# A change to a kernel

A Trainium2 kernel in raw Bass. Each change is traced through the code before it is run; then its result is given, and at the end why.

## The inputs

From the reference program:

~~~python
D_MODEL = 2048
BATCH = 1
SEQ = 256
DEPTH = 1
MIX_WIDTH = D_MODEL
GROUP_WIDTH = MIX_WIDTH // 4
HEAD_DIM = 128
N_HEADS_PER_MIXER = GROUP_WIDTH // HEAD_DIM
CHUNK = 128
SHORT_CONV = 3
CONFORMER_CONV = 31
POOL_WINDOWS = (2, 4, 8, 16)
POOL_GROUP = GROUP_WIDTH // len(POOL_WINDOWS)
D_FF = ((8 * D_MODEL // 3 + 255) // 256) * 256
PLE_DIM = 256
EPS = 1e-6
A_COLS = 2 * GROUP_WIDTH
B_COLS = 3 * GROUP_WIDTH
C_COLS = 2 * GROUP_WIDTH
D_COLS = GROUP_WIDTH
IN_COLS = A_COLS + B_COLS + C_COLS + D_COLS
N_MIXERS = 4
N_SWA = (DEPTH + 3) // N_MIXERS
N_RWKV = (DEPTH + 2) // N_MIXERS
N_MLSTM = (DEPTH + 1) // N_MIXERS
N_FOX = DEPTH // N_MIXERS
SWA_HEAD_DIM = 64
SWA_HEADS = D_MODEL // SWA_HEAD_DIM
SWA_KV_HEADS = SWA_HEADS // 8
SWA_GROUP = SWA_HEADS // SWA_KV_HEADS
SWA_WIDTH = SWA_HEADS * SWA_HEAD_DIM
SWA_KV_WIDTH = SWA_KV_HEADS * SWA_HEAD_DIM
SWA_IN = 2 * SWA_WIDTH + 2 * SWA_KV_WIDTH
SWA_WINDOW = 128
SWA_BLOCK = 128
REL_BUCKETS = 32
RWKV_N_MIX = 6
def setup_inputs(seed=0):
    out = dict(first_inputs(seed))
    for name, value in second_inputs(seed + 1).items():
        if name != "x":
            out[name + "_2"] = value
    return out
def setup_inputs(seed=0):
    import zlib
    import numpy as np
    out = dict(_drawn_inputs(seed))
    spreads = {}
    factors = {'sgu_ln_g': 5.931,
     'sgu_ln_b': 8.0,
     'sgu_b': 4.144,
     'cf_conv_b': 4.358,
     'cf_ln_g': 3.477,
     'cf_ln_b': 8.0,
     'norm_ple_g': 7.846,
     'rel_bias_2': 2.821,
     'swa_norm_2': 4.48,
     'swa_q_gain_2': 8.0,
     'swa_k_gain_2': 8.0,
     'swa_sinks_2': 32.509}
    for name, (base, spread) in spreads.items():
        noise = np.random.default_rng([zlib.crc32(name.encode()), seed]).standard_normal(out[name].shape)
        drawn = base * np.exp(spread * noise) if base else spread * noise
        out[name] = __import__('jax').numpy.asarray(drawn.astype(out[name].dtype))
    for name, factor in factors.items():
        out[name] = (out[name] * factor).astype(out[name].dtype)
    return out
~~~

## The kernel

This version passes the check below. Parts that the changes do not touch are left out, as marked.

~~~python
import numpy as np
from contextlib import ExitStack
import concourse.bass as bass
import concourse.mybir as mybir
F32 = mybir.dt.float32
F32R = mybir.dt.float32r
ALU = mybir.AluOpType
ACT = mybir.ActivationFunctionType
AX = mybir.AxisListType.X
P = 128
D = 2048
S = 256
T = S // P
CW = 512
NG = D // CW
KT = D // P
CK = 2
EPS = 1e-6
RAW = 8
SPL = 4
TAPS = 31
WINDOWS = (2, 4, 8, 16)
HD = 64
HG = 8
MASKED = -1e30
IN_ORDER = (6, 5, 2, 4, 3, 7, 1, 0)
U_G, U_A, U_H, U_CG, U_BG, U_D, U_V, U_U = range(8)
OUT_ROWS = (4, 6, 12, 14, 0, 2, 8, 10)
SWA_ORDER = (4, 0, 1, 2, 3, 5, 6, 7, 8)
UNITS = [(8, e) for e in "adadaaaa"]
UNITS += [(1, "a")] * 4
UNITS += [(8, "d")] * 4
FFN_UNIT = len(UNITS)
for _round in range(3):
    _pairs = 4 if _round < 2 else 3
    UNITS += [(8, "a"), (8, "d")] * _pairs
    UNITS += [(2 * _pairs, "d")] * 4
PLE_UNIT = len(UNITS)
UNITS += [(8, "a")] * 4
SWA_UNIT = len(UNITS)
UNITS += [(8, "a")] * 9
SO_UNIT = len(UNITS)
UNITS += [(8, "d")] * 4
START = [sum(n for n, _ in UNITS[:u]) for u in range(len(UNITS) + 1)]
PROJ_UNIT, OUT_UNIT = 8, 12
HALVES = "d" + "xx" * 4 + "d" + "dx" + "aa" + "aa" + "dd" + "aa" + "xx" + "dd" + "aa" + "xx"
H_MIX, H_X, H_VEC, H_INIT, H_HC, H_SC, H_BG, H_PZ, H_PO, H_CB, H_CN, H_OA = 0, 1, 9, 10, 12, 14, 16, 18, 20, 22, 24, 26
H_FFN = len(HALVES)
HALVES += "xx"
H_HID = len(HALVES)
HALVES += "xx" * 3
H_PLE = len(HALVES)
HALVES += "xx"
H_SWA = len(HALVES)
HALVES += "xx"
H_Q, H_PT, H_PV = {}, {}, {}
for _g in range(5):
    if _g == 0:
        H_Q[0] = len(HALVES)
        HALVES += "aa"
        continue
    q = _g - 1
    H_PT[q, 0] = len(HALVES); HALVES += "aa"
    H_PV[q, 0] = len(HALVES); HALVES += "d"
    H_PT[q, 1] = len(HALVES); HALVES += "aa"
    if _g < 4:
        H_Q[_g] = len(HALVES); HALVES += "aa"
    H_PV[q, 1] = len(HALVES); HALVES += "d"
    H_PT[q, 2] = len(HALVES); HALVES += "aa"
    H_PV[q, 2] = len(HALVES); HALVES += "d"
H_OG = len(HALVES)
HALVES += "xx"
T_FFN, T_HID, T_PLE, T_SWA, T_OG = 0, 3, 11, 14, 17
ROUNDS = ((0, 0, 8, 1), (1, 0, 4, 2), (1, 4, 4, 2))
BUSY = (35, 40, 47, 56, 57, 60, 61, 62, 63)
class Lap:
    def __init__(self, oct=0, a=0, d=0, h=0, turns=0):
        self.oct, self.a, self.d, self.h, self.turns = oct, a, d, h, turns
    @classmethod
    def at(cls, r, j=0):
        return cls(12 * r + 2 * j, 4 * r + j, 8 * r + j, 2 * r, 3 * r + j)
ONCE = Lap()
def bucket_rows():
    n = np.arange(3 * P)
    dist = n - (P - 1)
    valid = (dist >= 0) & (dist < P)
    dd = np.where(valid, dist, 0)
    exact = 16
    large = exact + (np.log(np.maximum(dd, 1).astype(np.float32) / exact) / np.log(P / exact)
                     * (32 - exact)).astype(np.int32)
    bucket = np.where(dd < exact, dd, np.minimum(large, 31))
    rows = np.zeros((33, 3 * P), np.float32)
    rows[bucket[valid], n[valid]] = 1.0
    rows[32, ~valid] = MASKED
    return rows
def pool_counts():
    return np.array([[min(t + 1, w) for w in WINDOWS for t in range(16)]], np.float32)
def build(nc, x, p, norm_mix_g, w_in, sgu_ln_g, sgu_ln_b, sgu_w, sgu_b, sc_conv_w, cf_conv_w,
          cf_conv_b, cf_ln_g, cf_ln_b, pool_w, pool_scale, w_out, norm_ffn_g, w_gate, w_up, w_down,
          norm_ple_g, w_ple_gate, w_ple_proj, final_norm_g, rel_bias, swa_norm, swa_w_in,
          swa_q_gain, swa_k_gain, swa_sinks, swa_w_out, buckets, counts, out, bias_rows):
    def rows(w):
        return w.rearrange("l (k p) n -> p (l k) n", p=P)
    win_v, wout_v, wg_v, wu_v, wd_v = map(rows, (w_in, w_out, w_gate, w_up, w_down))
    wpg_v, wpp_v, swi_v, swo_v = map(rows, (w_ple_gate, w_ple_proj, swa_w_in, swa_w_out))
    x_v = x.rearrange("b (t p) n -> p (b t) n", p=P)
    out_v = out.rearrange("b (t p) n -> p (b t) n", p=P)
    with ExitStack() as ctx:
        def sb(name, shape, dt=F32):
            return ctx.enter_context(nc.sbuf_tensor(name, shape, dt))
        def bank(name):
            return ctx.enter_context(nc.psum_tensor(name, [P, 512], F32))
        def sem(name):
            return ctx.enter_context(nc.semaphore(name))
        w_raw = sb("w_raw", [P, RAW, CK, CW])
        w_hi = sb("w_hi", [P, SPL, CK, CW], F32R)
        w_lo = sb("w_lo", [P, SPL, CK, CW], F32R)
        yh, yl = sb("yh", [P, KT, S], F32R), sb("yl", [P, KT, S], F32R)
        hh, hl = sb("hh", [P, KT, S], F32R), sb("hl", [P, KT, S], F32R)
        resid = sb("resid", [P, T, D])
        wide = sb("wide", [P, T, D])
        big = sb("big", [P, D])
        tile = [sb(f"tile{i}", [P, 1024]) for i in range(8)]
        def tok(i):
            return tile[i][:].rearrange("p (t n) -> p t n", t=T)
        def feat(i):
            return tile[i][:].rearrange("p (k n) -> p k n", k=4)
        ident = sb("ident", [P, P])
        vec = sb("vec", [P, 114])
        cw = sb("cw", [P, TAPS * 4])
        gfs = sb("gfs", [P, KT])
        gqk = sb("gqk", [P, 1])
        sinks = sb("sinks", [P, 32])
        rcount = sb("rcount", [P, 4, 16])
        first16 = sb("first16", [P, 4, 16])
        minus_half = sb("minus_half", [P, 16])
        ssq = sb("ssq", [P, 4, T, NG])
        ssq_x1 = sb("ssq_x1", [P, T])
        ms = sb("ms", [P, 12, 16])
        eps_ms = sb("eps_ms", [P, 12, 16])
        rs = sb("rs", [P, 12, 16])
        rr = sb("rr", [P, T])
        st = sb("st", [P, 8, 6])
        mv = sb("mv", [P, 8, 2])
        cst = sb("cst", [P, T, 6])
        cmv = sb("cmv", [P, T, 2])
        smx = sb("smx", [P, 12, 8])
        negm = sb("negm", [P, 12, 8])
        ssink = sb("ssink", [P, 12, 8])
        ssum = sb("ssum", [P, 12, 8])
        rden = sb("rden", [P, 12, 8])
        V_MIX, V_FFN, V_PLE, V_FIN, V_SWA = 0, 16, 32, 48, 64
        V_CB, V_LG, V_LB, V_SC, V_PS, V_SB, V_Q, V_K = 80, 84, 88, 92, 104, 108, 112, 113
        R_X, R_SGU, R_CONF, R_FFN, R_PLE, R_FIN, R_SWA, R_K, R_Q = range(9)
        acc = [[bank(f"acc{i}{t}") for t in range(T)] for i in range(2)]
        tp = [bank(f"tp{i}") for i in range(2)]
        sp = [bank(f"sp{i}") for i in range(2)]
        x_in = [sem(f"x_in{c}") for c in range(8)]
        mix_in = sem("mix_in")
# ... lines 160 to 193 left out
        expd = sem("expd")
        og_ready = sem("og_ready")
        last_bank = sem("last_bank")
        last_sums = sem("last_sums")
        turned = sem("turned")
        turned_hi = sem("turned_hi")
        turned_lo = sem("turned_lo")
        k_turned = sem("k_turned")
        stored = sem("stored")
        def wait_left(eng, u, lap=ONCE):
            e = UNITS[u][1]
            n = sum(1 for _, o in UNITS[:u + 1] if o == e)
            eng.wait_ge(left[e], n + (lap.a if e == "a" else lap.d))
        def wait_unit(eng, u, lap=ONCE):
            eng.wait_ge(used, START[u + 1] + 8 * lap.oct)
        def taker(h):
            return "a" if HALVES[h] == "a" else "d"
        def wait_half_left(eng, h, lap=ONCE):
            n = sum(1 for i in range(h + 1) if taker(i) == taker(h))
            eng.wait_ge(tp_left[taker(h)], n + (lap.h if taker(h) == "d" else 0))
        def wait_half(eng, h, lap=ONCE):
            eng.wait_ge(tp_ready, h + 1 + lap.h)
        def hi_count(h):
            return sum(1 for i in range(h + 1) if HALVES[i] == "x")
        def bank_of(h):
            return (sp if h in (H_X + 2, H_X + 3, H_X + 6, H_X + 7) else tp)[h % 2]
        def before(h):
            if h in (H_MIX, H_X, H_X + 2, H_X + 3):
                return None
            return h - 4 if H_X + 4 <= h <= H_X + 9 else h - 2
        def half_tile(h):
            return bank_of(h)[:].rearrange("p (k n) -> p k n", k=2)
# ... lines 226 to 246 left out
        TURN = 3
        def conv_operands(lag, f):
            col = 4 * (TAPS - 1 - lag) + f
            return feat(0)[:, f, 0:S - lag], cw[:, col:col + 1], vec[:, V_CB + f:V_CB + f + 1]
# ... lines 251 to 253 left out
            def load(s, view, k, col, lap=ONCE):
                if s >= RAW:
                    sp_.wait_ge(lo_ready, s - RAW + 1 + 8 * lap.oct)
                sp_.dma_start(w_raw[:, s % RAW], view[:, bass.ds(k, CK), bass.ds(col, CW)]).then_inc(
                    raw_in[s % RAW], 16)
# ... lines 259 to 272 left out
            def load_pair(s, col, lap=ONCE):
                for c in range(8):
                    load(s + c, wg_v, CK * c, col, lap)
                for c in range(8):
                    load(s + 8 + c, wu_v, CK * c, col, lap)
# ... lines 278 to 324 left out
            def rsqrt(k, src, n, scale):
                pool.wait_ge(want, k + 1)
                pool.tensor_scalar(eps_ms[:, k, 0:n], src, scale, EPS, ALU.mult, ALU.add).then_inc(eps_done, 1)
                pool.wait_ge(eps_done, k + 1)
                pool.tensor_tensor(rs[:, k, 0:n], eps_ms[:, k, 0:n], minus_half[:, 0:n], ALU.pow).then_inc(got, 1)
# ... lines 330 to 339 left out
            def load_bias(g):
                src = bass.AP(bias_rows.tensor, g * HG * 3 * P, [[1, P], [3 * P, HG], [1, 2 * P]])
                pool.dma_start(big[:].rearrange("p (h n) -> p h n", h=HG), src).then_inc(bias_in, 16)
# ... lines 343 to 354 left out
        def _(act):
            def split(s, lap=ONCE):
                act.wait_ge(raw_in[s % RAW], 16 * (s // RAW + 1) + 16 * lap.oct)
                if s >= SPL:
                    act.wait_ge(used, s - SPL + 1 + 8 * lap.oct)
                act.activation(w_hi[:, s % SPL], w_raw[:, s % RAW], ACT.Copy).then_inc(hi_ready, 1)
            def take(u, dst, func, scale, lap=ONCE):
                wait_unit(act, u, lap)
                for t in range(T):
                    s_ = scale if isinstance(scale, float) else scale[:, t:t + 1]
                    last = act.activation(dst[:, t], acc[u % 2][t][:], func, scale=s_)
                last.then_inc(left["a"], 1)
            def high(h, dst, gains=None, lap=ONCE, halves=2):
                for i in range(halves):
                    wait_half(act, h + i, lap)
                    if gains is None:
                        last = act.activation(dst[:, 2 * i:2 * i + 2], half_tile(h + i), ACT.Copy)
                    else:
                        for k in range(2):
                            last = act.activation(dst[:, 2 * i + k], half_tile(h + i)[:, k], ACT.Copy,
                                                  scale=gains[:, 2 * i + k:2 * i + k + 1])
                    last.then_inc(feat_hi, 1)
            def turned_high(n, dst, gains=None, lap=ONCE, turned_in=TURN):
                act.wait_ge(turned, n + 1 + lap.turns)
                if gains is None:
                    last = act.activation(dst, feat(turned_in), ACT.Copy)
                else:
                    for k in range(4):
                        last = act.activation(dst[:, k], feat(TURN)[:, k], ACT.Copy, scale=gains[:, k:k + 1])
                last.then_inc(turned_hi, 1)
            def ffn_turned_high(j):
                turned_high(T_FFN + j, yh[:, 4 * j:4 * j + 4], vec[:, V_FFN + 4 * j:V_FFN + 4 * j + 4])
            def ple_turned_high(j):
                turned_high(T_PLE + j, yh[:, 4 * j:4 * j + 4], vec[:, V_PLE + 4 * j:V_PLE + 4 * j + 4])
            def swa_turned_high(j):
                turned_high(T_SWA + j, hh[:, 4 * j:4 * j + 4], gfs[:, 4 * j:4 * j + 4])
            def copy(h, dst, scale=1.0):
                for i in range(2):
                    wait_half(act, h + i)
                    act.activation(dst[:, 512 * i:512 * (i + 1)], tp[(h + i) % 2][:], ACT.Copy,
                                   scale=scale).then_inc(tp_left["a"], 1)
            def square(row, j, junk=6):
                if row or j:
                    act.wait_ge(squares, 8 * row + 2 * j)
                for t in range(T):
                    act.activation(tok(junk)[:, t], resid[:, t, CW * j:CW * (j + 1)], ACT.Square,
                                   accum_out=ssq[:, row, t, j:j + 1]).then_inc(squares, 1)
# ... lines 402 to 405 left out
            for u in range(8):
                for c in range(8):
# ... lines 408 to 443 left out
                    if (u, c) == (7, 5):
                        high(H_PO, hh[:, 4:8], vec[:, V_PS:V_PS + 4])
            wide_v = wide[:]
            for j in range(4):
                split(START[PROJ_UNIT + j])
# ... lines 449 to 477 left out
            def pair(s, u, lap, kt=None, first=False, fresh=False):
                for c in range(16):
# ... lines 480 to 489 left out
                    if c == 11:
                        if first:
                            act.wait_ge(got, R_FFN + 1)
                        else:
                            wait_left(act, u - 1, lap)
                        take(u, tok(0), ACT.Silu, rf, lap)
            pair(START[FFN_UNIT], FFN_UNIT, ONCE, first=True)
            with act.Fori(0, 2) as r:
                with act.Fori(0, 3) as j:
                    pair(START[FFN_UNIT + 2], FFN_UNIT + 2, Lap.at(r, j), kt=j * 4)
                for d in range(4):
                    for c in range(8):
                        split(START[FFN_UNIT + 8 + d] + c, Lap.at(r))
                        if (d, c) == (0, 5):
                            high(H_HID, hh[:, 12:16], None, Lap.at(r))
                pair(START[FFN_UNIT + 12], FFN_UNIT + 12, Lap.at(r))
            base = FFN_UNIT + 26
            with act.Fori(0, 2) as j:
                lap = Lap(2 * j, j, j, 0, j)
                for c in range(16):
                    split(START[base] + c, lap)
                    if c == 9:
                        turned_high(T_HID + 6, hh[:, bass.ds(j * 4, 4)], None, lap)
                    if c == 11:
                        wait_left(act, base - 1, lap)
                        take(base, tok(0), ACT.Silu, rf, lap)
            for d in range(4):
                for c in range(6):
                    split(START[base + 4 + d] + c)
                    if (d, c) == (0, 5):
                        high(H_HID + 4, hh[:, 8:12])
                    if d and c == 4:
                        wait_left(act, base + 4 + d - 1)
                        square(2, d - 1)
                    if d >= 2 and c == 1:
                        ple_turned_high(d - 2)
            rp = rs[:, R_PLE]
            for j in range(NG):
                for c in range(8):
                    split(START[PLE_UNIT + j] + c)
                    if (j, c) == (0, 1):
                        ple_turned_high(2)
                    if j == 0 and c == 4:
                        wait_left(act, PLE_UNIT - 1)
                        square(2, 3)
                    if j == 0 and c == 5:
                        high(H_PLE, yh[:, 12:16], vec[:, V_PLE + 12:V_PLE + 16])
                    if j and c == 3:
                        if j == 1:
                            act.wait_ge(got, R_PLE + 1)
                        else:
                            act.wait_ge(x1_ready, j - 1)
                        take(PLE_UNIT + j - 1, tok(0), ACT.Sigmoid, rp)
                    if j and c == 4:
                        act.wait_ge(x1_ready, j)
                        square(3, j - 1)
                    if j >= 2 and c == 1:
                        swa_turned_high(j - 2)
            def exp(g, r):
                n = 3 * g + r
                _, h0, nh, nk = ROUNDS[r]
                act.wait_ge(smax, n + 1)
                sv = tile[(2, 6)[n % 2]][:].rearrange("p (h n) -> p h n", h=nh)
                for i in range(nh):
                    act.activation(sv[:, i], sv[:, i], ACT.Exp, bias=negm[:, n, i:i + 1],
                                   accum_out=ssum[:, n, i:i + 1])
                act.activation(ssink[:, n, 0:nh], ssink[:, n, 0:nh], ACT.Exp).then_inc(expd, 1)
            for v in range(9):
                for c in range(8):
                    split(START[SWA_UNIT + v] + c)
                    if (v, c) == (0, 1):
                        swa_turned_high(2)
                    if (v, c) == (0, 3):
                        act.wait_ge(x1_ready, 3)
                        take(PLE_UNIT + 3, tok(0), ACT.Sigmoid, rp)
                    if (v, c) == (0, 4):
                        act.wait_ge(x1_ready, 4)
                        square(3, 3)
                    if (v, c) == (0, 5):
                        high(H_SWA, hh[:, 12:16], gfs[:, 12:16])
                    if (v, c) in ((0, 7), (1, 0)):
                        t = v
                        act.wait_ge(x1_ready, 5)
                        act.activation(wide[:, t], resid[:, t], ACT.Square,
                                       accum_out=ssq_x1[:, t:t + 1]).then_inc(squares, 1)
                    if (v, c) == (1, 3):
                        act.wait_ge(prod, 2)
                        take(SWA_UNIT, tok(0), ACT.Copy, rr)
                    if c == 0 and 3 <= v <= 6:
                        copy(H_Q[v - 3], tile[4], gqk[:, 0:1])
                    if c == 1 and v >= 7:
                        turned_high(T_OG + v - 7, yh[:, 4 * (v - 7):4 * (v - 7) + 4], turned_in=5)
                    if c == 2 and 4 <= v <= 7:
                        copy(H_PT[v - 4, 2], tile[7])
                    if c == 2 and 3 <= v <= 6:
                        exp(v - 3, 0)
                    if c == 3 and 2 <= v <= 5:
                        take(SWA_UNIT + v - 1, tok(1), ACT.Copy, rr)
                    if c == 3 and v >= 6:
                        if v > 6:
                            act.wait_ge(og_ready, v - 6)
                        take(SWA_UNIT + v - 1, tok(1), ACT.Silu, rr)
                    if c == 4 and 3 <= v <= 6:
                        exp(v - 3, 1)
                    if c == 5 and 3 <= v <= 6:
                        copy(H_PT[v - 3, 0], tile[7])
                    if c == 6 and 3 <= v <= 6:
                        exp(v - 3, 2)
                    if c == 7 and 3 <= v <= 6:
                        copy(H_PT[v - 3, 1], tile[7])
            for j in range(NG):
                for c in range(8):
                    split(START[SO_UNIT + j] + c)
                    if (j, c) == (0, 1):
                        turned_high(T_OG + 2, yh[:, 8:12], turned_in=5)
                    if (j, c) == (0, 3):
                        act.wait_ge(og_ready, 3)
                        take(SO_UNIT - 1, tok(1), ACT.Silu, rr)
                    if (j, c) == (0, 5):
                        high(H_OG, yh[:, 12:16])
        @block.vector
        def _(dve):
            steps = [0]
            def step(ins):
                steps[0] += 1
                ins.then_inc(vstep, 1)
                dve.wait_ge(vstep, steps[0])
            def split(s, lap=ONCE):
                dve.wait_ge(hi_ready, s + 1 + 8 * lap.oct)
                dve.tensor_tensor(w_lo[:, s % SPL], w_raw[:, s % RAW], w_hi[:, s % SPL].bitcast(F32),
                                  ALU.subtract).then_inc(lo_ready, 1)
            def low(h, dst, hi, gains=None, lap=ONCE, halves=2):
                for i in range(halves):
                    dve.wait_ge(feat_hi, hi_count(h + i) + lap.h)
                    if gains is None:
                        last = dve.tensor_tensor(dst[:, 2 * i:2 * i + 2], half_tile(h + i),
                                                 hi[:, 2 * i:2 * i + 2].bitcast(F32), ALU.subtract)
                    else:
                        for k in range(2):
                            f = 2 * i + k
                            last = dve.scalar_tensor_tensor(dst[:, f], half_tile(h + i)[:, k], gains[:, f:f + 1],
                                                            hi[:, f].bitcast(F32), ALU.mult, ALU.subtract)
                    last.then_inc(tp_left["d"], 1)
            def turn(src, quarters, done=None, turn_in=TURN):
                for q in quarters:
                    for r in range(4):
                        block = src[P // 4 * q:P // 4 * (q + 1)].rearrange("p t (k r n) -> p t k r n", k=4, r=4)[:, :, :, r]
                        into = feat(turn_in)[P // 4 * r:P // 4 * (r + 1)].rearrange(
                            "p k (t q n) -> p t k q n", t=T, q=4)[:, :, :, q]
                        last = dve.transpose(into, block)
                if done is not None:
                    last.then_inc(done, 1)
            def turned_low(n, dst, hi, gains=None, lap=ONCE, turned_in=TURN):
                dve.wait_ge(turned_hi, n + 1 + lap.turns)
                if gains is None:
                    last = dve.tensor_tensor(dst, feat(turned_in), hi.bitcast(F32), ALU.subtract)
                else:
                    for k in range(4):
                        last = dve.scalar_tensor_tensor(dst[:, k], feat(TURN)[:, k], gains[:, k:k + 1],
                                                        hi[:, k].bitcast(F32), ALU.mult, ALU.subtract)
                last.then_inc(turned_lo, 1)
            def ffn_turned_low(j):
                q = slice(4 * j, 4 * j + 4)
                turned_low(T_FFN + j, yl[:, q], yh[:, q], vec[:, V_FFN + 4 * j:V_FFN + 4 * j + 4])
            def ple_turned_low(j):
                q = slice(4 * j, 4 * j + 4)
                turned_low(T_PLE + j, yl[:, q], yh[:, q], vec[:, V_PLE + 4 * j:V_PLE + 4 * j + 4])
            def swa_turned_low(j):
                q = slice(4 * j, 4 * j + 4)
                turned_low(T_SWA + j, hl[:, q], hh[:, q], gfs[:, q])
            def add_resid(u, j, lap=ONCE):
                wait_unit(dve, u, lap)
                for t in range(T):
                    cols = resid[:, t, CW * j:CW * (j + 1)]
                    last = dve.tensor_tensor(cols, acc[u % 2][t][:], cols, ALU.add)
                last.then_inc(left["d"], 1)
            def request(k, count):
                dve.wait_ge(squares, count)
                dve.tensor_reduce(ms[:, k, 0:T], ssq[:, {R_X: 0, R_FFN: 1, R_PLE: 2, R_FIN: 3}[k]], AX,
                                  ALU.add).then_inc(want, 1)
# ... lines 670 to 672 left out
            def conv_steps(lag):
                for f in range(4):
                    dst, (src, w_, bias) = feat(1)[:, f, lag:S], conv_operands(lag, f)
                    if lag == 0:
                        dve.tensor_scalar(dst, src, w_, bias, ALU.mult, ALU.add).then_inc(conv, 1)
                    else:
                        dve.wait_ge(conv, 4 * (lag - 1) + f + 1)
                        dve.scalar_tensor_tensor(dst, src, w_, dst, ALU.mult, ALU.add).then_inc(conv, 1)
            for u in range(8):
                for c in range(8):
# ... lines 683 to 727 left out
                    if (u, c) == (5, 0):
                        wait_half_left(dve, H_SC + 1)
                        for lag in range(3):
                            for f in range(4):
                                col = V_SC + 4 * (2 - lag) + f
                                src, dst = feat(4)[:, f, 0:S - lag], feat(5)[:, f, lag:S]
                                if lag == 0:
                                    last = dve.tensor_scalar(dst, src, vec[:, col:col + 1], None, ALU.mult)
                                else:
                                    last = dve.scalar_tensor_tensor(dst, src, vec[:, col:col + 1], dst, ALU.mult, ALU.add)
                            step(last)
# ... lines 739 to 802 left out
            for j in range(NG):
                for c in range(8):
# ... lines 805 to 822 left out
                    if j and c >= 4:
                        if c == 4:
                            wait_left(dve, OUT_UNIT + j - 1)
                        turn(resid[:, :, CW * (j - 1):CW * j], (c - 4,), turned if c == 7 else None)
                    if j >= 2 and c == 1:
                        ffn_turned_low(j - 2)
            rf = rs[:, R_FFN]
            def hidden(u, lap=ONCE):
                wait_left(dve, u, lap)
                wait_unit(dve, u + 1, lap)
                for t in range(T):
                    last = dve.scalar_tensor_tensor(tok(1)[:, t], acc[(u + 1) % 2][t][:], rf[:, t:t + 1],
                                                    tok(0)[:, t], ALU.mult, ALU.mult)
                last.then_inc(left["d"], 1)
            def pair(s, u, lap, before, n=None, kt=None, first=False):
                for c in range(16):
# ... lines 839 to 846 left out
                    if kt is not None and 5 <= c <= 8:
                        if c == 5:
                            wait_left(dve, u - 1, lap)
                        turn(tok(1), (c - 5,), turned if c == 8 else None)
                    if kt is not None and c == 9:
                        turned_low(n, hl[:, bass.ds(kt, 4)], hh[:, bass.ds(kt, 4)], None, lap)
# ... lines 853 to 872 left out
            for d in range(4):
                for c in range(6):
# ... lines 875 to 881 left out
                    if d and c >= 3:
                        if c == 3:
                            wait_left(dve, base + 4 + d - 1)
                        turn(resid[:, :, CW * (d - 1):CW * d], (c - 3,))
                    if d >= 2 and c == 0:
                        turn(resid[:, :, CW * (d - 2):CW * (d - 1)], (3,), turned)
                    if d >= 2 and c == 1:
                        ple_turned_low(d - 2)
            def add_gated(j):
                wait_left(dve, PLE_UNIT + j)
                step(dve.tensor_tensor(tok(0), tok(0), wide[:, :, CW * j:CW * (j + 1)], ALU.mult))
                cols = resid[:, :, CW * j:CW * (j + 1)]
                dve.tensor_tensor(cols, cols, tok(0), ALU.add).then_inc(x1_ready, 1)
            for j in range(NG):
                for c in range(8):
                    split(START[PLE_UNIT + j] + c)
                    if (j, c) == (0, 0):
                        turn(resid[:, :, 2 * CW:3 * CW], (3,), turned)
                    if (j, c) == (0, 1):
                        ple_turned_low(2)
# ... lines 902 to 908 left out
                    if j and c >= 4:
                        if c == 4:
                            dve.wait_ge(x1_ready, j)
                        turn(resid[:, :, CW * (j - 1):CW * j], (c - 4,), turned if c == 7 else None)
                    if j >= 2 and c == 1:
                        swa_turned_low(j - 2)
            def query_stats(g):
                dve.wait_ge(q_squares, g + 1)
                dve.tensor_reduce(ms[:, R_Q + g, :], tile[5][:].rearrange("p (h n) -> p h n", n=HD), AX,
                                  ALU.add).then_inc(want, 1)
            def softmax_max(g, r):
                n = 3 * g + r
                t, h0, nh, nk = ROUNDS[r]
                dve.wait_ge(scores, n + 1)
                if r == 0:
                    dve.wait_ge(got, R_Q + g + 1)
                    dve.wait_ge(bias_in, 16 * (g + 2))
                w = P * nk
                sv = tile[(2, 6)[n % 2]][:].rearrange("p (h n) -> p h n", h=nh)
                bias = big[:].rearrange("p (h n) -> p h n", h=HG)
                for i in range(nh):
                    src = sp[i % 2][:, w * (i // 2):w * (i // 2) + w]
                    h = h0 + i
                    last = dve.scalar_tensor_tensor(sv[:, i], src, rs[:, R_Q + g, 8 * t + h:8 * t + h + 1],
                                                    bias[:, h, 0:w][:, ::-1], ALU.mult, ALU.add)
                last.then_inc(scored, 1)
                dve.wait_ge(scored, n + 1)
                step(dve.tensor_reduce(smx[:, n, 0:nh], sv, AX, ALU.max))
                snk = sinks[:, HG * g + h0:HG * g + h0 + nh]
                step(dve.tensor_tensor(smx[:, n, 0:nh], smx[:, n, 0:nh], snk, ALU.max))
                dve.tensor_scalar(negm[:, n, 0:nh], smx[:, n, 0:nh], -1.0, None, ALU.mult)
                dve.tensor_tensor(ssink[:, n, 0:nh], snk, smx[:, n, 0:nh], ALU.subtract).then_inc(smax, 1)
            def weighted(g, r):
                n = 3 * g + r
                t, h0, nh, nk = ROUNDS[r]
                dve.wait_ge(expd, n + 1)
                step(dve.tensor_tensor(rden[:, n, 0:nh], ssum[:, n, 0:nh], ssink[:, n, 0:nh], ALU.add))
                step(dve.reciprocal(rden[:, n, 0:nh], rden[:, n, 0:nh]))
                h = H_PV[g, r]
                wait_half(dve, h)
                dst = wide[:, t, CW * g + HD * h0:CW * g + HD * (h0 + nh)].rearrange("p (h n) -> p h n", n=HD)
                src = tp[h % 2][:, 0:HD * nh].rearrange("p (h n) -> p h n", n=HD)
                by = rden[:, n, 0:nh].unsqueeze(2).to_broadcast([P, nh, HD])
                dve.tensor_tensor(dst, src, by, ALU.mult).then_inc(tp_left["d"], 1)
            def gated(g):
                wait_left(dve, SWA_UNIT + 5 + g)
                cols = wide[:, :, CW * g:CW * (g + 1)]
                if g == 3:
                    wait_half_left(dve, H_PV[3, 2])
                dve.tensor_tensor(cols, cols, tok(1), ALU.mult).then_inc(og_ready, 1)
            for v in range(9):
                for c in range(8):
                    split(START[SWA_UNIT + v] + c)
                    if (v, c) == (0, 1):
                        swa_turned_low(2)
                    if (v, c) == (0, 3):
                        add_gated(3)
                    if (v, c) == (0, 5):
                        low(H_SWA, hl[:, 12:16], hh[:, 12:16], gfs[:, 12:16])
                        request(R_FIN, 32)
                    if (v, c) == (0, 6):
                        dve.wait_ge(got, R_FIN + 1)
                        dve.wait_ge(bias_in, 16)
                        for t in range(T):
                            last = dve.scalar_tensor_tensor(resid[:, t], resid[:, t], rs[:, R_FIN, t:t + 1], big[:],
                                                            ALU.mult, ALU.mult)
                        last.then_inc(x1_ready, 1)
                    if (v, c) == (1, 1):
                        dve.wait_ge(squares, 34)
                        dve.engine_nop().then_inc(want, 1)
                    if (v, c) == (1, 2):
                        dve.wait_ge(got, R_SWA + 1)
                        dve.tensor_tensor(rr[:], rs[:, R_FIN, 0:T], rs[:, R_SWA, 0:T], ALU.mult).then_inc(prod, 1)
                    if (v, c) == (2, 0):
                        wait_left(dve, SWA_UNIT)
                        kv = tok(0)[:, :, 0:256]
                        step(dve.tensor_tensor(tok(5)[:, :, 0:256], kv, kv, ALU.mult))
                        for t in range(T):
                            last = dve.tensor_reduce(ms[:, R_K, 4 * t:4 * t + 4],
                                                     tok(5)[:, t, 0:256].rearrange("p (h n) -> p h n", n=HD), AX, ALU.add)
                        last.then_inc(want, 1)
                    if (v, c) == (2, 1):
                        dve.wait_ge(got, R_K + 1)
                        for t in range(T):
                            k_ = tok(0)[:, t, 0:256].rearrange("p (h n) -> p h n", n=HD)
                            by = rs[:, R_K, 4 * t:4 * t + 4].unsqueeze(2).to_broadcast([P, 4, HD])
                            kd = tok(2)[:, t].rearrange("p (h d n) -> p h d n", h=4, d=2)
                            for d in range(2):
                                last = dve.tensor_tensor(kd[:, :, d], k_, by, ALU.mult)
                        step(last)
                    if v == 2 and 2 <= c <= 5:
                        turn(tok(2), (c - 2,), k_turned if c == 5 else None, turn_in=3)
                    if c == 1 and v >= 7:
                        q = slice(4 * (v - 7), 4 * (v - 7) + 4)
                        turned_low(T_OG + v - 7, yl[:, q], yh[:, q], turned_in=5)
                    if c == 1 and 4 <= v <= 7:
                        weighted(v - 4, 1)
                    if c == 1 and 3 <= v <= 6:
                        softmax_max(v - 3, 0)
                    if c == 3 and 3 <= v <= 6:
                        softmax_max(v - 3, 1)
                    if c == 3 and 4 <= v <= 7:
                        weighted(v - 4, 2)
                    if c == 7 and 2 <= v <= 5:
                        query_stats(v - 2)
                    if c == 3 and v >= 6:
                        gated(v - 6)
                    if c >= 4 and v >= 6:
                        if c == 4:
                            dve.wait_ge(og_ready, v - 5)
                        turn(wide[:, :, CW * (v - 6):CW * (v - 5)], (c - 4,), turned if c == 7 else None, turn_in=5)
                    if c == 5 and 3 <= v <= 6:
                        softmax_max(v - 3, 2)
                    if c == 6 and 3 <= v <= 6:
                        weighted(v - 3, 0)
            for j in range(NG):
                for c in range(8):
                    split(START[SO_UNIT + j] + c)
                    if (j, c) == (0, 1):
                        turned_low(T_OG + 2, yl[:, 8:12], yh[:, 8:12], turned_in=5)
                    if (j, c) == (0, 3):
                        gated(3)
                    if (j, c) == (0, 5):
                        low(H_OG, yl[:, 12:16], yh[:, 12:16])
                    if j and c == 3:
                        add_resid(SO_UNIT + j - 1, j - 1)
            for t in range(T):
                dve.wait_ge(last_bank, t + 1)
                cols = resid[:, t, 3 * CW:]
                dve.tensor_tensor(cols, acc[(SO_UNIT + 3) % 2][t][:], cols, ALU.add).then_inc(last_sums, 1)
        @block.tensor
        def _(pe):
            def chunk(s, u, c, xh, xl, lap=ONCE, by_bank=None):
                if c == 0 and u >= 2:
                    wait_left(pe, u - 2, lap)
                pe.wait_ge(lo_ready, s + 1 + 8 * lap.oct)
                n = UNITS[u][0]
                for t in range(T):
                    for k in range(CK):
                        f = CK * c + k
                        dst, tk = acc[u % 2][t][:], slice(P * t, P * (t + 1))
                        pe.matmul(dst, xh[:, f, tk], w_lo[:, s % SPL, k], start=(f == 0), stop=False)
                        pe.matmul(dst, xh[:, f, tk], w_hi[:, s % SPL, k], start=False, stop=False)
                        last = pe.matmul(dst, xl[:, f, tk], w_hi[:, s % SPL, k], start=False,
                                         stop=(f == CK * n - 1))
                    if by_bank is not None:
                        last.then_inc(by_bank, 1)
                if by_bank is None:
                    last.then_inc(used, 1)
            def free(h, lap=ONCE):
                if before(h) is not None:
                    wait_half_left(pe, before(h), lap)
            def to_features(h, src, lap=ONCE):
                for i in range(2):
                    free(h + i, lap)
                    for k in range(2):
                        for t in range(T):
                            f = 2 * i + k
                            last = pe.transpose(half_tile(h + i)[:, k, P * t:P * (t + 1)],
                                                src[:, t, P * f:P * (f + 1)], ident[:])
                    last.then_inc(tp_ready, 1)
            def blocks(h, src, n=8):
                for b in range(n):
                    i = b // 4
                    if b % 4 == 0:
                        free(h + i)
                    last = pe.transpose(tp[(h + i) % 2][:, P * (b % 4):P * (b % 4 + 1)], src(b), ident[:])
                    if b % 4 == 3:
                        last.then_inc(tp_ready, 1)
            def keep_busy(n):
                for _ in range(n):
                    pe.matmul(acc[1][0][:, 0:P], ident[:], ident[:], start=True, stop=True)
            pe.wait_ge(consts, 3)
            keep_busy(5)
            pe.wait_ge(mix_in, 16)
            pe.transpose(tp[H_MIX % 2][:, 0:KT], tile[0][0:KT, 0:P], ident[0:KT, 0:KT]).then_inc(tp_ready, 1)
            def turn_x(c):
                pe.wait_ge(x_in[c], 16)
                free(H_X + c)
                for k in range(2):
                    for t in range(T):
                        f = CK * c + k
                        last = pe.transpose(half_tile(H_X + c)[:, k, P * t:P * (t + 1)],
                                            resid[:, t, P * f:P * (f + 1)], ident[:])
                last.then_inc(tp_ready, 1)
            def first_chunk(c):
                def products(xs, ws, start, stop):
                    for t in range(T):
                        for k in range(CK):
                            f = CK * c + k
                            last = pe.matmul(acc[0][t][:], xs[:, f, P * t:P * (t + 1)], ws[:, c % SPL, k],
                                             start=start and f == 0, stop=stop and f == KT - 1)
                    return last
                pe.wait_ge(feat_hi, hi_count(H_X + c))
                pe.wait_ge(hi_ready, c + 1)
                products(yh, w_hi, True, False)
# ... lines 1105 to 1112 left out
            for u in range(8):
                for c in range(8):
                    if u == 0:
                        first_chunk(c)
                    else:
                        chunk(START[u] + c, u, c, yh, yl)
                    if (u, c) == (1, 0):
# ... lines 1120 to 1187 left out
            def pair(s, u, lap, first=False):
                for c in range(16):
                    if first and c in (0, 2, 4):
                        pe.wait_ge(turned_lo, T_FFN + c // 2 + 1)
                    if first and c == 6:
                        wait_half_left(pe, H_FFN + 1)
                    chunk(s + c, u + c // 8, c % 8, yh, yl, lap)
                    if first and c == 2:
                        wait_left(pe, OUT_UNIT + 3)
                        to_features(H_FFN, resid[:, :, 3 * CW:])
            pair(START[FFN_UNIT], FFN_UNIT, ONCE, first=True)
            with pe.Fori(0, 2) as r:
# ... lines 1200 to 1202 left out
                for d in range(4):
                    for c in range(8):
                        if (d, c) == (0, 0):
                            pe.wait_ge(turned_lo, T_HID + 3 + lap.turns)
                        if (d, c) == (0, 6):
                            wait_half_left(pe, H_HID + 1, lap)
# ... lines 1209 to 1216 left out
            for d in range(4):
                for c in range(6):
                    u = base + 4 + d
                    if (d, c) == (0, 0):
                        pe.wait_ge(turned_lo, T_HID + 8)
                    if (d, c) == (0, 4):
                        wait_half_left(pe, H_HID + 5)
# ... lines 1224 to 1227 left out
            for j in range(NG):
                for c in range(8):
                    u = PLE_UNIT + j
                    if j == 0 and c in (0, 2, 4):
                        pe.wait_ge(turned_lo, T_PLE + c // 2 + 1)
                    if (j, c) == (0, 6):
                        wait_half_left(pe, H_PLE + 1)
# ... lines 1235 to 1238 left out
            def score(g, r):
# ... lines 1240 to 1254 left out
                last.then_inc(scores, 1)
            def turn(g, r):
                n = 3 * g + r
                pe.wait_ge(expd, n + 1)
                blocks(H_PT[g, r], lambda b: tile[(2, 6)[n % 2]][:, P * b:P * (b + 1)])
            def weigh(g, r):
                t, h0, nh, nk = ROUNDS[r]
                wait_half_left(pe, H_PT[g, r] + 1)
                h = H_PV[g, r]
                free(h)
                for i in range(nh):
                    for k in range(nk):
                        last = pe.matmul(tp[h % 2][:, HD * i:HD * (i + 1)], tile[7][:, P * (nk * i + k):P * (nk * i + k + 1)],
                                         tok(0)[:, k, 256 + HD * g:256 + HD * (g + 1)], start=(k == 0), stop=(k == nk - 1))
                last.then_inc(tp_ready, 1)
            for v in range(9):
                for c in range(8):
                    u = SWA_UNIT + v
                    if v == 0 and c in (0, 2, 4):
                        pe.wait_ge(turned_lo, T_SWA + c // 2 + 1)
                    if (v, c) == (0, 6):
                        wait_half_left(pe, H_SWA + 1)
# ... lines 1277 to 1284 left out
                    if c == 2 and 3 <= v <= 6:
                        turn(v - 3, 0)
                        score(v - 3, 2)
                    if c == 3 and 3 <= v <= 6:
                        weigh(v - 3, 0)
                    if c == 4 and 3 <= v <= 6:
                        turn(v - 3, 1)
                    if c == 5 and 2 <= v <= 5:
                        wait_left(pe, u - 1)
# ... lines 1294 to 1298 left out
                    if c == 7 and 3 <= v <= 6:
                        turn(v - 3, 2)
            for j in range(NG):
                for c in range(8):
                    u = SO_UNIT + j
                    if j == 0 and c in (0, 2, 4):
                        pe.wait_ge(turned_lo, T_OG + c // 2 + 1)
                    if (j, c) == (0, 6):
                        wait_half_left(pe, H_OG + 1)
                    chunk(START[u] + c, u, c, yh, yl, by_bank=last_bank if (j, c) == (NG - 1, 7) else None)
                    if (j, c) == (0, 3):
                        pe.wait_ge(og_ready, 4)
                        to_features(H_OG, wide[:, :, 3 * CW:])
_INS = ["x", "p", "norm_mix_g", "w_in", "sgu_ln_g", "sgu_ln_b", "sgu_w", "sgu_b", "sc_conv_w", "cf_conv_w",
        "cf_conv_b", "cf_ln_g", "cf_ln_b", "pool_w", "pool_scale", "w_out", "norm_ffn_g", "w_gate", "w_up",
        "w_down", "norm_ple_g", "w_ple_gate", "w_ple_proj", "final_norm_g", "rel_bias_2", "swa_norm_2",
        "swa_w_in_2", "swa_q_gain_2", "swa_k_gain_2", "swa_sinks_2", "swa_w_out_2"]
def kernel(**inputs):
# ... lines 1317 to 1322 left out
    for name in _INS:
        a = _np.ascontiguousarray(inputs[name])
        arrays[f"in_{name}"] = a
        args.append(nc.dram_tensor(f"in_{name}", a.shape, _mybir.dt.from_np(a.dtype), kind="ExternalInput").ap())
    for name, a in (("buckets", bucket_rows()), ("counts", pool_counts())):
        arrays[f"const_{name}"] = a
        args.append(nc.dram_tensor(f"const_{name}", a.shape, _mybir.dt.float32, kind="ExternalInput").ap())
    out = nc.dram_tensor("out", (1, S, D), _mybir.dt.float32, kind="ExternalOutput").ap()
    bias_rows = nc.dram_tensor("bias_rows", (32, 3 * P), _mybir.dt.float32, kind="Internal").ap()
# ... lines 1332 to 1335 left out
~~~

## The check

Each version is built for the chip and then run in the instruction-level simulator with its race detector on. The run must end, and the outputs must be finite and agree with the reference within bounds. A version can fail by a data race, a semaphore race, a deadlock, NaN or inf, wrong values, a read of memory that it has not written, or a refusal by the build. The simulator fills memory that was never written with NaN and refuses most reads of bytes that still belong to an earlier tile.

## Change 1, to the kernel above

~~~diff
--- before.py
+++ after.py
@@ -71,6 +71,7 @@
 H_OG = len(HALVES)
 HALVES += "xx"
 T_FFN, T_HID, T_PLE, T_SWA, T_OG = 0, 3, 11, 14, 17
+OG_TURNS = [(7, 2), (7, 3), (7, 4), (7, 5), (7, 7), (8, 0), (8, 1), (8, 2), (8, 4), (8, 5), (8, 6), (8, 7)]
 ROUNDS = ((0, 0, 8, 1), (1, 0, 4, 2), (1, 4, 4, 2))
 BUSY = (35, 40, 47, 56, 57, 60, 61, 62, 63)
 class Lap:
@@ -577,7 +578,7 @@
                         take(SWA_UNIT, tok(0), ACT.Copy, rr)
                     if c == 0 and 3 <= v <= 6:
                         copy(H_Q[v - 3], tile[4], gqk[:, 0:1])
-                    if c == 1 and v >= 7:
+                    if (v, c) in ((7, 6), (8, 3)):
                         turned_high(T_OG + v - 7, yh[:, 4 * (v - 7):4 * (v - 7) + 4], turned_in=5)
                     if c == 2 and 4 <= v <= 7:
                         copy(H_PT[v - 4, 2], tile[7])
@@ -998,7 +999,7 @@
                         step(last)
                     if v == 2 and 2 <= c <= 5:
                         turn(tok(2), (c - 2,), k_turned if c == 5 else None, turn_in=3)
-                    if c == 1 and v >= 7:
+                    if (v, c) in ((7, 6), (8, 3)):
                         q = slice(4 * (v - 7), 4 * (v - 7) + 4)
                         turned_low(T_OG + v - 7, yl[:, q], yh[:, q], turned_in=5)
                     if c == 1 and 4 <= v <= 7:
@@ -1013,10 +1014,11 @@
                         query_stats(v - 2)
                     if c == 3 and v >= 6:
                         gated(v - 6)
-                    if c >= 4 and v >= 6:
-                        if c == 4:
-                            dve.wait_ge(og_ready, v - 5)
-                        turn(wide[:, :, CW * (v - 6):CW * (v - 5)], (c - 4,), turned if c == 7 else None, turn_in=5)
+                    if (v, c) in OG_TURNS:
+                        g, q = divmod(OG_TURNS.index((v, c)), 4)
+                        if q == 0:
+                            dve.wait_ge(og_ready, g + 1)
+                        turn(wide[:, :, CW * g:CW * (g + 1)], (q,), turned if q == 3 else None, turn_in=5)
                     if c == 5 and 3 <= v <= 6:
                         softmax_max(v - 3, 2)
                     if c == 6 and 3 <= v <= 6:
~~~

### Trace

1. Hunks, in order.
 - Constants: `OG_TURNS` adds twelve (v, c) positions, (7,2) to (8,7). The file defines no other list of that name in the printed lines.
 - ACT: `turned_high(T_OG + v - 7, ...)` moves from (7,1) and (8,1) to (7,6) and (8,3). It reads tile5, writes yh[:, 0:4] or yh[:, 4:8], waits `turned`, and increments `turned_hi`.
 - DVE: `turned_low` moves the same way. It reads tile5 and yh, writes yl, waits `turned_hi`, and increments `turned_lo`.
 - DVE: the quarter transposes of `wide` into tile5 move from (6..8, 4..7) to `OG_TURNS`, with `dve.wait_ge(og_ready, g + 1)` at q == 0.

2. Index arithmetic. `divmod(index, 4)` gives g=0 at (7,2),(7,3),(7,4),(7,5); g=1 at (7,7),(8,0),(8,1),(8,2); g=2 at (8,4),(8,5),(8,6),(8,7). Every group gets quarters 0 to 3. The third group's positions are unchanged. The old wait was `v - 5`, which is 1, 2, 3 for v = 6, 7, 8; the new one is g+1, also 1, 2, 3. No wait was lost in number. `turned` still gets one increment per group, at (7,5), (8,2) and (8,7), so its values become T_OG+1, T_OG+2, T_OG+3 in order.

3. Does each conversion find its group complete? ACT at (7,6) runs `act.wait_ge(turned, n + 1 + lap.turns)` with n=17, so it needs 18. That is the increment at (7,5). At (8,3), n=18 needs 19, given at (8,2). At SO (0,1), n=19 needs 20, given at (8,7). DVE's `turned_low` waits `turned_hi` 18, 19, 20. The values match, and `last.then_inc(done, 1)` sits on the last transpose of q=3. DVE is strict FIFO, and earlier quarters are separated from it by splits and by other transposes.

4. Is `wide` valid at the new reads? `gated(v - 6)` runs at (6,3), (7,3), (8,3) and increments `og_ready` to 1, 2, 3. Group 0 is read from (7,2) after `og_ready` ≥ 1. Group 1 is read from (7,7) after ≥ 2. Group 2 is read from (8,4) after ≥ 3. At (7,3), `weighted(3, 2)` writes columns of group 3 and `gated(1)` writes columns 512 to 1023, while quarter 1 of group 0 reads columns 0 to 511. These do not overlap. At (7,1), `weighted(3, 1)` writes group 3 as well. The later start leaves group 0 unchanged, since `weighted(0, 2)` ran at (4,3) and nothing printed rewrites it.

5. Is tile5 free at the new writes? Its earlier user is the squares buffer read by `query_stats(v - 2)` for v ≤ 5, last at (5,7). Starting at (7,2) rather than (6,4) only adds distance. The fill of tile5 for those squares lies in left-out lines, but `q_squares` reaches 4 before that last read, and g stops at 3.

6. tile5 is now reused sooner. `turned_low` for group 0 reads it at (7,6), and quarter 0 of group 1 overwrites it at (7,7). Could ACT still be reading? `turned_high` increments `turned_hi` on completion of its one activation, and `turned_low` waits for that before it issues, so DVE's later write comes after ACT's read.

7. The remaining hazard is DVE against itself. Before, a wait on `og_ready` ≥ 2 at (7,4) followed `gated(1)` at (7,3), which was issued after `turned_low` at (7,1), so it also showed `turned_low` finished. Now `gated(1)` precedes `turned_low` at (7,6), so that indirect cover is gone at (7,7). Is a write after a read on the same engine safe here? The Trainium skill's PSUM page describes strict FIFO, and its VectorE page has the next op held until the pipe empties and reports the missing cover as stale reads after a write, removed by one intervening DVE op. Here the earlier access is a read whose inputs are consumed before it drains, and `split(START[SWA_UNIT + 7] + 7)` stands between. In the (5,0) block, `dst` of feat(5) is written and read back by the same queue across lags, which is the stronger form of dependence, but there `step(last)` waits between lags. For group 1 to 2, `turned_low` at (8,3) is followed by `gated(2)`, and (8,4) waits `og_ready` ≥ 3, so that reuse is fully covered.

8. Order inside trip (8,3). ACT does split, then `turned_high` (needs 19, from (8,2)), then `act.wait_ge(og_ready, 2)` and the take of unit SWA+7 into tok(1). DVE does split, `turned_low`, then `gated(2)`, which waits for that take. ACT's conversion needs nothing of DVE's (8,3), so no cycle forms. `og_ready` 2 was given at (7,3).

9. Deadlock at (7,6). ACT blocks until DVE finishes (7,5). DVE must pass (7,3): `weighted(3, 2)` needs `expd` 12, given by ACT's `exp(3, 2)` at (6,6), and the PV half from PE, which needs the ACT copy of H_PT[3,2] at (7,2). `gated(1)` needs ACT's take at (7,3). All of these precede (7,6) in ACT's program. The place of `weigh(3, 2)` on PE is left out, but PE's chunk (7,4) needs DVE's split (7,4), which follows `weighted(3, 2)`; the order that finished before requires it earlier than that chunk. ACT's splits up to (7,6) already satisfy every `hi_ready` DVE needs through (7,5). A stall at (7,6) therefore resolves.

10. Deadlock at (8,3). ACT waits for DVE's (8,2), which needs `hi_ready` for chunks up to (8,2), already issued by ACT. PE chunk (8,0) needs the bank of unit SWA+6, freed by ACT's take at (7,3). No wait points forward.

11. Destination yh and yl. The SWA units read hh, as `swa_turned_high` fills it; the PLE units read yh long before. The new writes come later than the old ones. PE waits `turned_lo` ≥ 18, 19, 20 at SO c = 0, 2, 4, and these come from DVE at (7,6), (8,3) and SO (0,1). The first two values are issued before unit SO begins its splits.

12. Operand legality is unchanged: the same 32×32 transposes, the same shapes, no new buffer. `turned_low` has two SBUF inputs, tile5 and yh, both starting at partition 0, so the quadrant hang rule is not touched.

13. Weighing. Counts match, the data of each group is complete before its transposes, and each wait is satisfied by earlier program text. The riskiest new access is the write of tile5 at (7,7), right after its read at (7,6). ACT's side is closed by `dve.wait_ge(turned_hi, n + 1 + lap.turns)`, DVE's own side by queue order with a split between. The forecast is a pass, with small doubt about how that same-engine reuse is judged.

Verdict before the run: it passes the check (chance of passing: 90 in 100).

### Result

The version failed with a data race.

~~~text
RaceCondition: Single-core race (core 0)
WRITE(tile5) without proper synchronization with prior op READ(tile5) which is DVE instruction #1293, but this WRITE is only synchronized with DVE instructions through #1291.
Prior Instruction I-5079 : DVE TensorTensor wait:S[turned_hi]>=18 out=[dt.float32r@yl_set:[[4096, 128], [1, 1024]]] in=[dt.float32@tile5_set:[[1024, 128], [1, 1024]], dt.float32@yh_set:[[4096, 128], [1, 1024]]] op=AluOpType.subtract  update:S[turned_lo]++1
Current Instruction I-5083 : DVE StreamTranspose wait:S[og_ready]>=2 out=[dt.float32@tile5_set:[[1024, 32], [128, 2], [256, 4], [1, 32]]] in=[dt.float32@wide_set+512:[[4096, 32], [2048, 2], [128, 4], [1, 32]]] 
~~~

## Trying a fix

Step 7 names this reuse but wrongly clears it: I-5083, quarter 0 at (7,7), overwrites tile5 with cover through #1291, while its reader I-5079 is #1293. Queue order with a split is no wait. The repair awaits that reader's `turned_lo` increment: 18 for group 1, generally `T_OG + g`.

~~~diff
--- before.py
+++ after.py
@@ -1019,4 +1019,5 @@
                         if q == 0:
                             dve.wait_ge(og_ready, g + 1)
+                            dve.wait_ge(turned_lo, T_OG + g)
                         turn(wide[:, :, CW * g:CW * (g + 1)], (q,), turned if q == 3 else None, turn_in=5)
                     if c == 5 and 3 <= v <= 6:
~~~

The three new waits need `turned_lo` 17, 18 and 19, raised by the conversions before (7,2), at (7,6) and at (8,3), all earlier in the same queue, so no cycle forms. Group 1 can write tile5 only after I-5079 completes. Later increments of `turned_lo` follow the waits. The remaining risk is a second fault that the first one hid; the other moved accesses are covered by `turned_hi` and `og_ready`, so a pass is likely. Chance of passing: 94 in 100.

The patched version passed the check.

The run confirms that waiting for `turned_lo` ≥ 18 clears the reported pair; the patched version was not run on a chip. The patch cures the fault and keeps every moved position. It gives up any overlap of the group 0 conversion with the transpose at (7,7). The waits for 17 and 19 are redundant: `og_ready` ≥ 1 and ≥ 3 already follow those conversions. No run tested the 18 alone.

## Why change 1 failed

The race detector asks for a synchronization that reaches the read, even on one engine. Before the change, `gated(1)` followed `turned_low`, so its `og_ready` increment covered the read.

Harm on a chip is unclear. The Trainium skill's VectorE page says the drain is no data-visibility fence, but its stale results are reads after writes, removed by one intervening DVE op. The pair here is a write after a read, with a split between.

The trace in hindsight. Step 7 went wrong. It found the exact pair and stated that "that indirect cover is gone at (7,7)", then closed the point with strict FIFO, draining and an intervening split. It assumed that queue order satisfies the race detector for a write after a read. The VectorE page it relied on warns against treating the drain as a fence and says that a next op which is not held starts earlier. Its measured remedy concerned a different hazard.

The (5,0) block gives no proof by analogy. Its reuse of `feat(5)` passes with the wait of `step(last)` between lags, so it could not vouch for this pair.

Listing, for (7,7), the latest DVE instruction proved by each wait would have shown the gap: `og_ready` ≥ 2 stops at (7,3), and `turned_hi` ≥ 18 reaches only the transposes at (7,5). Step 13 repeated the error with "queue order with a split between". Step 4 also has a slip. It says that nothing printed rewrites group 0 after `weighted(0, 2)` at (4,3), but `gated(0)` does so at (6,3). That is before both the old and the new start of the transposes, so the step's conclusion about the later start stands. The cover that step 7 found for group 2 through `og_ready` ≥ 3 holds, as do the position and semaphore counts of steps 2 and 3.

To carry over. When a read of a reused scratch tile moves past the instruction whose semaphore gates the next overwrite, check which earlier instructions that semaphore still proves. Do this for reader and writer on the same Vector queue too, since the race detector here did not accept queue order for the pair.
